# A change to a kernel

A Trainium2 kernel in Tile. Each change is traced through the code before it is run; then its result is given, and at the end why.

## The inputs

From the reference program:

~~~python
D_MODEL = 1024
BATCH = 1
SEQ = 256
DEPTH = 1
CHUNK = 64
N_META = 16
D_MIX = D_MODEL
A_WIDTH = D_MIX // 2
A_HEAD_DIM = 64
A_HEADS = A_WIDTH // (2 * A_HEAD_DIM)
B_WIDTH = D_MIX - A_WIDTH
B_KEY_DIM = 128
B_VAL_DIM = 128
B_HEADS = B_WIDTH // B_VAL_DIM
ROPE_THETA = 10000.0
Q_BLOCK = 128
A_QK = A_HEADS * 2 * A_HEAD_DIM
A_V = A_HEADS * 2 * A_HEAD_DIM
B_QF = B_HEADS * B_KEY_DIM
B_IG = B_HEADS * B_VAL_DIM
IN_SPLITS = (A_QK, A_QK, A_V, B_QF, B_QF, B_IG, B_IG)
D_IN = A_QK * 2 + A_V + B_QF * 2 + B_IG * 2
N_EXPERTS = 32
TOP_K = 4
D_EXPERT = D_MODEL
SWIGLU_ALPHA = 1.702
SWIGLU_LIMIT = 7.0
EXPERT_BLOCK = 256
DEEPNORM_ALPHA = (2 * DEPTH) ** 0.25
DEEPNORM_BETA = (8 * DEPTH) ** -0.25
LN_EPS = 1e-5
RMS_EPS = 1e-5
kernel_name = 'hybrid_diffattn_hgrn2_moe_block'
_drawn_inputs = setup_inputs
def setup_inputs(seed: int = 0) -> dict:
    key = jax.random.key(seed)
    ks = jax.random.split(key, 24)
    f32 = jnp.float32
    nrm = lambda k, s: jax.random.normal(k, s, f32)
    return {
        'x': nrm(ks[0], (BATCH, SEQ, D_MODEL)),
        'meta_tokens': nrm(ks[1], (N_META, D_MODEL)),
        'ln_emb_g': 1.0 + 0.02 * nrm(ks[2], (D_MODEL,)),
        'ln_emb_b': 0.02 * nrm(ks[3], (D_MODEL,)),
        'w_in': nrm(ks[4], (DEPTH, D_MODEL, D_IN)) * D_MODEL ** -0.5,
        'lambda_q1': 0.1 * nrm(ks[5], (DEPTH, A_HEAD_DIM)),
        'lambda_k1': 0.1 * nrm(ks[6], (DEPTH, A_HEAD_DIM)),
        'lambda_q2': 0.1 * nrm(ks[7], (DEPTH, A_HEAD_DIM)),
        'lambda_k2': 0.1 * nrm(ks[8], (DEPTH, A_HEAD_DIM)),
        'subln_g': 1.0 + 0.02 * nrm(ks[9], (DEPTH, 2 * A_HEAD_DIM)),
        'hgrn_lb_table': 0.5 * nrm(ks[10], (DEPTH + 1, B_QF)),
        'hgrn_norm_g': 1.0 + 0.02 * nrm(ks[11], (DEPTH, B_VAL_DIM)),
        'w_out': nrm(ks[12], (DEPTH, D_MIX, D_MODEL)) * (D_MIX ** -0.5) * DEEPNORM_BETA,
        'ln1_g': 1.0 + 0.02 * nrm(ks[13], (DEPTH, D_MODEL)),
        'ln1_b': 0.02 * nrm(ks[14], (DEPTH, D_MODEL)),
        'w_router': nrm(ks[15], (DEPTH, D_MODEL, N_EXPERTS)) * D_MODEL ** -0.5,
        'b_router': 0.01 * nrm(ks[16], (DEPTH, N_EXPERTS)),
        'w_gate_up': nrm(ks[17], (DEPTH, N_EXPERTS, D_MODEL, 2 * D_EXPERT)) * D_MODEL ** -0.5,
        'b_gate_up': 0.01 * nrm(ks[18], (DEPTH, N_EXPERTS, 2 * D_EXPERT)),
        'w_down': nrm(ks[19], (DEPTH, N_EXPERTS, D_EXPERT, D_MODEL)) * (D_EXPERT ** -0.5) * DEEPNORM_BETA,
        'b_down': 0.01 * nrm(ks[20], (DEPTH, N_EXPERTS, D_MODEL)),
        'ln2_g': 1.0 + 0.02 * nrm(ks[21], (DEPTH, D_MODEL)),
        'ln2_b': 0.02 * nrm(ks[22], (DEPTH, D_MODEL)),
    }
def setup_inputs(seed=0):
    import zlib
    import numpy as np
    out = dict(_drawn_inputs(seed))
    spreads = {}
    factors = {'lambda_q1': 8.0,
     'subln_g': 3.368,
     'hgrn_lb_table': 2.848,
     'hgrn_norm_g': 4.573,
     'b_router': 3.047,
     'b_gate_up': 8.0,
     'b_down': 8.0,
     'ln2_g': 2.745,
     'ln2_b': 2.828}
    for name, (base, spread) in spreads.items():
        noise = np.random.default_rng([zlib.crc32(name.encode()), seed]).standard_normal(out[name].shape)
        drawn = base * np.exp(spread * noise) if base else spread * noise
        out[name] = jnp.asarray(drawn.astype(out[name].dtype))
    for name, factor in factors.items():
        out[name] = (out[name] * factor).astype(out[name].dtype)
    return out
~~~

## The kernel

This version passes the check below. Parts that the changes do not touch are left out, as marked.

~~~python
import math
from contextlib import ExitStack
import numpy as np
import concourse.bacc as bacc
import concourse.bass as bass
import concourse.tile as tile
from concourse import mybir
from concourse.bass_utils import run_bass_kernel_spmd
F32 = mybir.dt.float32
F32R = mybir.dt.float32r
I32 = mybir.dt.int32
U32 = mybir.dt.uint32
AF = mybir.ActivationFunctionType
OP = mybir.AluOpType
PSUM = mybir.MemoryType.PSUM if hasattr(mybir, "MemoryType") else bass.MemoryType.PSUM
P = 128
D = 1024
T = 256
NM = 16
L = T + NM
NE = 32
SL = 64
KT = D // P
# ... lines 24 to 38 stand in the diff
NC_VEC, NC_VEC0 = 46, 16
STEPS = """
project 0
project 1, split 3, prefetch 1, split 4
project 2, fold 0, split 5
project 3
project 4, fold 1, split 6, split 7
# ... lines 46 to 63 left out
project 23, scores 0 1, split 24, split 25, turn 0 0, scores 1 0
project 24, rope_k 3, scores 1 1, turn 0 1, split 26, split 27
project 25, turn 1 0, scores 2 0, rope_q 3
project 26, turn 1 1, begin 0, scores 2 1, values_a 0, split 28
project 27, values_a 2, out_a 0, scores 3 0, begin 1, turn 2 0, values_a 1, mix 0 0, split 29, out_a 1, scores 3 1
turn 3 0, split 30, turn 2 1, mix 0 1, norm 0, values_a 3, out_a 2, mix 0 2, norm 1, turn 3 1, mix 1 0, split 31
mix 1 1, prefetch 3, norm 2, mix 1 2, out_a 3, mix 1 3, norm 3, split 32, mix 0 3, split 33, split 34, mix 1 4
# ... lines 71 to 78 stand in the diff
    c[:, C_ID:C_ID + P] = np.eye(P)
# ... lines 80 to 92 stand in the diff
    x = np.zeros((P, NC_MIX), np.float32)
    rot = np.zeros((P, P), np.float32)
    for m in range(2):
        for j in range(32):
# ... lines 97 to 103 stand in the diff
    ang = np.concatenate([ang, ang, ang, ang], axis=1).T
    x[:, E_COS:E_COS + L] = np.cos(ang)
    x[:, E_SIN:E_SIN + L] = np.sin(ang)
    for lv, m in enumerate((1, 2, 4, 8, 16)):
        tt = np.arange(P).reshape(-1, 2, m)[:, 1].reshape(-1)
        x[:, E_MSK + lv * 64:E_MSK + lv * 64 + 64] = (
            (i[:, None] // (2 * m) == tt[None, :] // (2 * m)) & ((i[:, None] // m) % 2 == 0))
    return c, x
def build(ctx, tc, x, meta, consts_d, mixc_d, vecs_d, rows_d, win_d, wout_d, wr_d, br_d, bgu_d, bdn_d, wexp_d, out):
    nc = tc.nc
    cpool = ctx.enter_context(tc.tile_pool(name="cpool", bufs=1))
    small = ctx.enter_context(tc.tile_pool(name="small", bufs=2))
    ps = ctx.enter_context(tc.tile_pool(name="ps", bufs=2, space=bass.MemoryType.PSUM))
# ... lines 117 to 122 left out
    ring = ctx.enter_context(tc.tile_pool(name="ring", bufs=RING))
# ... lines 124 to 128 left out
    def t1(name, shape=(P, L), dt=F32):
        return cpool.tile(list(shape), dt, name=name, tag="t1", bufs=T1)
    def t4(name, shape=(P, D), dt=F32):
        return cpool.tile(list(shape), dt, name=name, tag="t4", bufs=T4)
    h = cpool.tile([P, 2, D], F32, name="h")
    con = cpool.tile([P, NC_CONST], F32, name="con")
    vec = cpool.tile([P, NC_VEC], F32, name="vec")
    mixc = pool.tile([P, NC_MIX], F32, name="mixc")
# ... lines 137 to 139 left out
    def fetch(i):
        t = pool.tile([P, 1024], F32, name="wraw", tag="raw", bufs=RAW)
# ... lines 142 to 144 left out
    def split(i):
        raw = wraw.pop(i)
        hi = wpool.tile([P, 1024], F32R, name="whi", tag="hi", bufs=SPL)
        lo = wpool.tile([P, 1024], F32R, name="wlo", tag="lo", bufs=SPL)
        nc.scalar.copy(hi, raw)
        eng = nc.gpsimd if i < 3 or i % 2 else nc.vector
        eng.tensor_tensor(lo, raw, hi.bitcast(F32), op=OP.subtract)
        parts[i] = (hi, lo)
        if i + RAW < 36:
            fetch(i + RAW)
    epst = cpool.tile([P, 1], F32, name="epst")
    nc.vector.memset(epst, EPS)
    warm = small.tile([P, 1], F32, name="warm", bufs=1)
    nc.scalar.activation(warm, epst, AF.Sqrt)
# ... lines 159 to 161 left out
            nc.sync.dma_start(h[:, a, c * 512:(c + 1) * 512], xv[:, a, c * 512:(c + 1) * 512])
    nc.scalar.dma_start(con[:, 0:P], consts_d[:, 0:P])
    nc.scalar.dma_start(vec[:, 0:NC_VEC0], vecs_d[:, 0:NC_VEC0])
    ident = con[:, C_ID:C_ID + P]
    ones = con[:, C_ONE:C_ONE + P]
    for i in range(RAW):
        fetch(i)
# ... lines 169 to 175 stand in the diff
    nc.sync.dma_start(br, br_d)
    def row_bcast(r, name):
        t = t4(name)
        nc.sync.dma_start(t, bass.AP(tensor=rows_d.tensor, offset=rows_d.offset + r * D, ap=[[0, P], [1, D]]))
        return t
    def ln_stats(src, n, nm):
        st = small.tile([P, 2, 6], F32, name="st_" + nm, tag="st", bufs=3)
        for c in range(2):
            nc.vector.bn_stats(st[:n, c, :], src[:, c * 512:(c + 1) * 512])
        mv = small.tile([P, 2], F32, name="mv_" + nm, tag="mv", bufs=3)
        nc.vector.bn_aggr(mv[:n], st[:n])
        sd = small.tile([P, 1], F32, name="sd_" + nm, tag="sd", bufs=3)
        nc.scalar.activation(sd[:n], mv[:n, 1:2], AF.Sqrt, bias=epst[:n], scale=1.0)
        rs = small.tile([P, 1], F32, name="rs_" + nm, tag="rs", bufs=3)
        nc.vector.reciprocal(rs[:n], sd[:n])
# ... lines 191 to 197 left out
    for src, n, c0 in ((hm[:, :], NM, 0), (h[:, 0, :], P, NM), (h[:, 1, :], P, NM + P)):
        mu, rs = ln_stats(src, n, "e")
        nc.vector.tensor_scalar(src, src, mu, rs, op0=OP.subtract, op1=OP.mult)
        for k in range(KT):
            nc.tensor.transpose(tb[k][:, c0:c0 + n], src[:, k * P:(k + 1) * P], ident[:n, :n])
    for k in range(KT):
        h32 = t1("h32")
        nc.scalar.activation(h32, tb[k][:, 0:L], AF.Identity, bias=vec[:, V_EB + k:V_EB + k + 1],
                             scale=vec[:, V_EG + k:V_EG + k + 1])
        nc.vector.tensor_copy(hH[:, k, :], h32)
        nc.vector.tensor_tensor(hL[k], h32, hH[:, k, :].bitcast(F32), op=OP.subtract)
    lb = cpool.tile([P, 4], F32, name="lb")
    olb = cpool.tile([P, 4], F32, name="olb")
    nlam = cpool.tile([P, 1], F32, name="nlam")
    sub8 = cpool.tile([P, 1], F32, name="sub8")
    def bounds():
        nc.sync.dma_start(vec[:, NC_VEC0:], vecs_d[:, NC_VEC0:])
        lbd = small.tile([P, 4], F32, name="lbd", bufs=1)
        nc.vector.tensor_tensor(lbd, vec[:, V_LB:V_LB + 4], vec[:, V_LB + 4:V_LB + 8], op=OP.subtract)
        nc.scalar.activation(lb, lbd, AF.Sigmoid)
        nc.vector.tensor_scalar(olb, lb, -1.0, 1.0, op0=OP.mult, op1=OP.add)
        nc.vector.tensor_scalar(sub8, vec[:, V_SUB:V_SUB + 1], 1.0 - LAM0, None, op0=OP.mult)
    def lam():
        lp = small.tile([64, 2], F32, name="lp", bufs=1)
        nc.vector.tensor_tensor(lp, vec[0:64, V_LAM:V_LAM + 2], vec[0:64, V_LAM + 2:V_LAM + 4], op=OP.mult)
        b = bank("g")
        nc.tensor.matmul(b[:, 0:2], ones[0:64, :], lp, start=True, stop=True)
        le = small.tile([P, 2], F32, name="le", bufs=1)
        nc.scalar.activation(le, b[:, 0:2], AF.Exp)
        nc.vector.scalar_tensor_tensor(nlam, le[:, 1:2], -LAM0, le[:, 0:1], op0=OP.add, op1=OP.subtract)
    def router_fold(half):
# ... lines 229 to 238 stand in the diff
        nc.tensor.matmul(b[:, 0:NE], ones[0:1, :], br, start=True, stop=True)
        for k in range(KT):
            nc.tensor.matmul(b[:, NE:2 * NE], ones, wr[:, k, :], start=(k == 0), stop=(k == KT - 1))
        nc.vector.tensor_copy(brb, b[:, 0:NE])
        nc.vector.scalar_tensor_tensor(wr, b[:, None, NE:2 * NE].to_broadcast([P, KT, NE]), -1.0 / D, wr, op0=OP.mult,
                                       op1=OP.add)
    def residual():
        eg, eb = row_bcast(0, "eg"), row_bcast(1, "eb")
        rows["g1"], rows["b1"] = row_bcast(2, "g1"), row_bcast(3, "b1")
        for a in range(2):
            nc.gpsimd.tensor_tensor(h[:, a, :], h[:, a, :], eg, op=OP.mult)
            nc.gpsimd.tensor_tensor(h[:, a, :], h[:, a, :], eb, op=OP.add)
    rc, rings = [0], []
    def chunk(src, parts=1):
        i = rc[0]
        rc[0] += 1
        j = i if i < RING + 4 else (i - RING - 4) % (RING + 3)
        if i == RING + 1:
            t = cpool.tile([P, 4096], F32, name="wchunk", tag="yacc")
        elif j < RING:
            t = ring.tile([P, 4096], F32, name="wchunk", tag="w")
        else:
            t = rings[0 if j == RING else 1].tile([P, 4096], F32, name="wchunk", tag="w")
        for j in range(parts):
            js = slice(j * 4096 // parts, (j + 1) * 4096 // parts)
            nc.sync.dma_start(t[:, js], src[:, js])
        return t
    def project(i, n, post):
        whi, wlo = parts.pop(i)
        b = bank("pj")
        for k in range(KT):
            ks = slice(k * P, (k + 1) * P)
            for j, (w, v) in enumerate(((whi, hH[:, k]), (whi, hL[k]), (wlo, hH[:, k]))):
# ... lines 272 to 300 left out
    yHL = cpool.tile([P, 2, 8, T], F32R, name="yHL", tag="yacc")
    yH, yL = yHL[:, 0], yHL[:, 1]
    def post_f(m):
        def post(b):
            s, s2 = t1("sgf"), t1("sgn")
# ... lines 306 to 338 left out
    def hg_level(lv):
# ... lines 340 to 356 left out
        if m <= 64:
# ... lines 358 to 360 left out
            st["T"] = Tn
        bv = b.rearrange("p (i t) -> p i t", t=64)
        if m <= 16:
            msk = mixc[:, E_MSK + lv * 64:E_MSK + (lv + 1) * 64].bitcast(I32)
            dst = ATv.rearrange("p i (n u m) -> p i n u m", u=2, m=m)[:, :, :, 1, :]
            nc.vector.copy_predicated(
                dst, msk.rearrange("p (n m) -> p n m", m=m)[:, None, :, :].to_broadcast([P, 8, 64 // m, m]),
                bv.rearrange("p i (n m) -> p i n m", m=m))
        elif m <= 64:
            for q in range(64 // m):
                nc.scalar.copy(ATv[q * 2 * m:q * 2 * m + m, :, q * 2 * m + m:(q + 1) * 2 * m],
                               bv[q * 2 * m:q * 2 * m + m, :, q * m:(q + 1) * m])
        else:
            nc.scalar.copy(ATx.rearrange("p h t -> p (h t)"), b)
        if m <= 8:
# ... lines 376 to 378 left out
            nc.gpsimd.tensor_tensor(Kmv[:, :, 0, :], Kmv[:, :, 0, :], Tmv[:, :, 1:2].to_broadcast([P, nbm, m]), op=OP.mult)
# ... lines 380 to 382 left out
    def hg_meta():
        for c in range(2):
            b = bank("s")
            for j in range(2):
                nc.tensor.matmul(b[0:NM, j * T:(j + 1) * T], Km[:, 2 * c + j, :], Qx[:, 2 * c + j, :],
                                 start=True, stop=True)
            nc.scalar.copy(ATm[:, 2 * c:2 * c + 2, :].rearrange("p h t -> p (h t)"), b[0:NM])
    def post_v(nm, m):
        def post(b):
            s = take(vts, "vt")
            nc.scalar.copy(s, b)
            vals[nm, m] = s
        return post
    def v_turn(nm, m):
        vx, vm = vals[nm]
        s = vals.pop((nm, m))
        c = bank("g")
        nc.tensor.transpose(c[0:NM, 0:P], s[:, 0:NM], ident)
        for a in range(2):
            nc.tensor.transpose(c[:, P + a * P:2 * P + a * P], s[:, NM + a * P:NM + (a + 1) * P], ident)
# ... lines 403 to 405 left out
    def post_r(key, n):
        def post(b):
            s = take(rss, "rs")
            nc.scalar.copy(s[:, 0:n], b)
            rp[key] = s
        return post
    def rope(key, dst, m, n):
        s = rp.pop(key)
        c = bank("g")
        nc.tensor.matmul(c[:, 0:n], mixc[:, E_ROT:E_ROT + P], s[:, 0:n], start=True, stop=True)
        t = t1("rt")
        nc.vector.tensor_tensor(t[:, 0:n], c[:, 0:n], mixc[:, E_SIN + L - n:E_SIN + L], op=OP.mult)
        nc.gpsimd.tensor_tensor(s[:, 0:n], s[:, 0:n], mixc[:, E_COS + L - n:E_COS + L], op=OP.mult)
        nc.vector.tensor_tensor(dst[:, m, :], s[:, 0:n], t[:, 0:n], op=OP.add)
    os = {}
    def square(row, o):
        sq = t1("sq")
        nc.scalar.activation(sq[:, 0:T], o, AF.Square)
        os[row] = (o, sq)
# ... lines 425 to 433 stand in the diff
            nc.vector.tensor_tensor(sd, sd, sg[:, row - 4, :], op=OP.mult)
            gcol = vec[:, V_HN:V_HN + 1]
        y = t1("y32")[:, 0:T]
        nc.vector.scalar_tensor_tensor(y, o, gcol, sd, op0=OP.mult, op1=OP.mult)
        nc.scalar.copy(yH[:, row, :], y)
        nc.vector.tensor_tensor(yL[:, row, :], y, yH[:, row, :].bitcast(F32), op=OP.subtract)
    aT = {}
    def scores(hh, a):
        nk = NM + P * (a + 1)
        sc = [bank("s")[:, 0:nk] for m in range(2)]
        for m in range(2):
            nc.tensor.matmul(sc[m], qT[m * 64:(m + 1) * 64, hh, a * P:(a + 1) * P],
                             kT[m * 64:(m + 1) * 64, hh, 0:nk], start=True, stop=True)
        mx = small.tile([P, 2], F32, name="mx", bufs=3)
        for m in range(2):
            nc.vector.memset(sc[m][0:64, nk - 64:nk], -1e30)
            nc.vector.tensor_reduce(mx[:, m:m + 1], sc[m], axis=mybir.AxisListType.X, op=OP.max)
        nc.vector.tensor_scalar(mx, mx, -0.125, None, op0=OP.mult)
        p = take(prs, "pr")
        z = small.tile([P, 2], F32, name="z", bufs=3)
        for m in range(2):
            nc.scalar.activation(p[:, m, 0:nk], sc[m], AF.Exp, bias=mx[:, m:m + 1], scale=0.125,
# ... lines 456 to 459 left out
        nc.vector.scalar_tensor_tensor(p[:, 0, 0:nk], p[:, 0, 0:nk], z[:, 0:1], p[:, 1, 0:nk],
                                       op0=OP.mult, op1=OP.add)
        aT[hh, a] = p
    def a_turn(hh, a):
        p = aT.pop((hh, a))
# ... lines 465 to 468 left out
        nc.tensor.transpose(c[0:NM, 0:P], p[:, 0, 0:NM], ident)
        for s in range(a + 1):
            nc.tensor.transpose(c[:, (s + 1) * P:(s + 2) * P], p[:, 0, NM + s * P:NM + (s + 1) * P], ident)
        nc.scalar.copy(aTm[:, a * P:(a + 1) * P], c[0:NM, 0:P])
        nc.scalar.copy(aT0[:, a * P:(2 * a + 1) * P], c[:, P:(a + 2) * P])
    def out_a(hh):
        aTm, aT0 = aT.pop(hh)
        va, vam = vals["a"]
        o = bank("s")[:, 0:T]
        hs = slice(hh * P, (hh + 1) * P)
        nc.tensor.matmul(o, vam[:, hs], aTm, start=True, stop=False)
        nc.tensor.matmul(o, va[:, 0, hs], aT0[:, 0:T], start=False, stop=False)
        nc.tensor.matmul(o[:, P:T], va[:, 1, hs], aT0[:, T:T + P], start=False, stop=True)
        square(hh, o)
    def out_b(hh):
        vb, vbm = vals["b"]
        o = bank("s")[:, 0:T]
# ... lines 486 to 488 left out
        nc.tensor.matmul(o[:, P:T], vb[:, 0, hs], ATx[:, hh, :], start=False, stop=False)
        nc.tensor.matmul(o[:, P:T], vb[:, 1, hs], ATd[:, hh, 1, :], start=False, stop=True)
        square(4 + hh, o)
    posts = []
    for m in range(4):
        posts += [(L, post_f(m)), (T, post_q(m))]
    posts += [(L, post_v("b", m)) for m in range(4)]
    posts += [(T, post_g(m)) for m in range(4)]
    for m in range(4):
        posts += [(T, post_r(("q", m), T)), (L, post_r(("k", m), L))]
# ... lines 499 to 529 left out
    msk = cpool.tile([P, 2, NE], F32, name="msk")
    gat = cpool.tile([P, 2, NE], F32, name="gat")
    psm = cpool.tile([P, 2, NE], F32, name="psm")
    hTs, mus = {}, {}
    def total1(a):
        ha = h[:, a, :]
        for c in range(2):
            cs = slice(c * 512, (c + 1) * 512)
            nc.vector.scalar_tensor_tensor(ha[:, cs], ha[:, cs], ALPHA, mix[a][c], op0=OP.mult, op1=OP.add)
        mus[a] = ln_stats(ha, P, "l1")
    def turn1(a):
        hTs[a] = t4("h1T", (P, KT, P))
        for c in range(2):
            b = bank("s")
            for k in range(4):
                nc.tensor.transpose(b[:, k * P:(k + 1) * P], h[:, a, (c * 4 + k) * P:(c * 4 + k + 1) * P], ident)
            nc.scalar.copy(hTs[a][:, c * 4:c * 4 + 4, :], b.rearrange("p (k t) -> p k t", t=P))
    lg = bank("g").rearrange("p (a q e) -> p a q e", a=2, q=8)
    def logits(a):
        for k in range(KT):
            nc.tensor.matmul(lg[:, a, 0:4, :], hTs[a][:, k, :], wr[:, k, None, :].to_broadcast([P, 4, NE]),
                             start=(k == 0), stop=(k == KT - 1))
    ls = small.tile([P, 2, NE], F32, name="lgs", bufs=1)
    m8 = small.tile([P, 2, 8], F32, name="m8", bufs=1)
    def choose(a):
        nc.vector.scalar_tensor_tensor(ls[:, a, :], lg[:, a, 0, :], mus[a][1], brb, op0=OP.mult, op1=OP.add)
        i8 = small.tile([P, 8], U32, name="i8")
        nc.vector.max(m8[:, a, :], ls[:, a, :])
        nc.vector.max_index(i8, m8[:, a, :], ls[:, a, :])
        f8 = small.tile([P, 8], F32, name="f8")
        nc.vector.tensor_copy(f8, i8)
        eq = small.tile([P, 4, NE], F32, name="eq", bufs=1)
        nc.vector.tensor_tensor(eq, con[:, None, C_IOTA:C_IOTA + NE].to_broadcast([P, 4, NE]),
                                f8[:, 0:4][:, :, None].to_broadcast([P, 4, NE]), op=OP.is_equal)
        nc.vector.tensor_reduce(msk[:, a, :], eq.rearrange("p j e -> p e j"), axis=mybir.AxisListType.X, op=OP.add)
    cn = bank("g")[:, 0:2 * NE].rearrange("p (a e) -> p a e", a=2)
    def position(a):
        nc.tensor.matmul(cn[:, a, :], con[:, C_TRI:C_TRI + P], msk[:, a, :], start=True, stop=(a == 0))
        if a:
            nc.tensor.matmul(cn[:, a, :], ones, msk[:, 0, :], start=False, stop=True)
        nc.vector.scalar_tensor_tensor(psm[:, a, :], cn[:, a, :], 1.0, msk[:, a, :], op0=OP.add, op1=OP.mult)
    g1, b1 = rows["g1"], rows["b1"]
    def affine(a):
        mu, rs = mus[a]
        ha = h[:, a, :]
        nmr = small.tile([P, 1], F32, name="nmr")
        nc.vector.scalar_tensor_tensor(nmr, mu, -1.0, rs, op0=OP.mult, op1=OP.mult)
        c0 = 512 if a else 0
        if a:
            nc.vector.scalar_tensor_tensor(ha[:, 0:c0], ha[:, 0:c0], mu, g1[:, 0:c0], op0=OP.subtract, op1=OP.mult)
            nc.vector.scalar_tensor_tensor(ha[:, 0:c0], ha[:, 0:c0], rs, b1[:, 0:c0], op0=OP.mult, op1=OP.add)
        nc.scalar.activation(ha[:, c0:], ha[:, c0:], AF.Identity, bias=nmr, scale=rs)
        nc.gpsimd.tensor_tensor(ha[:, c0:], ha[:, c0:], g1[:, c0:], op=OP.mult)
        nc.gpsimd.tensor_tensor(ha[:, c0:], ha[:, c0:], b1[:, c0:], op=OP.add)
    def weigh(a):
        nm = small.tile([P, 1], F32, name="nm")
        nc.vector.tensor_scalar(nm, m8[:, a, 0:1], -1.0, None, op0=OP.mult)
        ex = small.tile([P, NE], F32, name="ex")
        nc.scalar.activation(ex, ls[:, a, :], AF.Exp, bias=nm, scale=1.0)
        e4 = small.tile([P, 4], F32, name="e4")
        zz = small.tile([P, 1], F32, name="zz")
# ... lines 591 to 600 stand in the diff
        w = P // n
        nc.vector.tensor_tensor(G[:, a], con[:, None, C_IOTA1:C_IOTA1 + w].to_broadcast([P, n, w]),
                                pc[:, a, :][:, :, None].to_broadcast([P, n, w]), op=OP.is_equal)
    def gather(G, amid=None):
        XT = t4("XT", (P, KT, P))
        bs = [bank("s") for _ in range(2)]
        for a in range(2):
            if a and amid:
                amid()
            for k in range(KT):
                nc.tensor.matmul(bs[k // 4][:, k % 4 * P:(k % 4 + 1) * P], h[:, a, k * P:(k + 1) * P],
                                 G[:, a].rearrange("p n w -> p (n w)"), start=(a == 0 and k % 4 == 0),
                                 stop=(a == 1 and k % 4 == 3))
        for c in range(2):
            (nc.vector.tensor_copy if c else nc.scalar.copy)(XT[:, c * 4:(c + 1) * 4, :],
                                                             bs[c].rearrange("p (k s) -> p k s", s=P))
        return XT
    def gated(G, gc, n):
        Gg = t1("Gg", (P, 2, n, P // n))
        nc.vector.tensor_tensor(Gg, G, gc[:, :, :, None].to_broadcast([P, 2, n, P // n]), op=OP.mult)
        return Gg
    def turned(Gg):
        cb = bank("g")
        for a in range(2):
            nc.tensor.transpose(cb[:, a * P:(a + 1) * P], Gg[:, a].rearrange("p n w -> p (n w)"), ident)
        C = t1("C", (P, 2, P))
        nc.vector.tensor_copy(C, cb[:, 0:T].rearrange("p (a t) -> p a t", a=2))
        return C
    def swiglu(gu):
        g = t1("g", (P, 256))
        up = t1("up", (P, 256))
        sgm = t1("sgm", (P, 256))
        nc.vector.tensor_scalar(g, gu[:, 0:256], 7.0, None, op0=OP.min)
        nc.scalar.activation(sgm, g, AF.Sigmoid, scale=1.702)
        nc.vector.tensor_scalar(up, gu[:, 256:512], 7.0, -7.0, op0=OP.min, op1=OP.max)
        nc.vector.scalar_tensor_tensor(up, up, 1.0, g, op0=OP.add, op1=OP.mult)
        nc.vector.tensor_tensor(up, up, sgm, op=OP.mult)
        return up
    def act_turn(up):
        tr = bank("g")
        for c in range(2):
            nc.tensor.transpose(tr[:, c * P:(c + 1) * P], up[:, c * P:(c + 1) * P], ident)
# ... lines 643 to 648 stand in the diff
                if p == q:
# ... lines 650 to 658 stand in the diff
                    for ab in range(2):
                        nc.tensor.matmul(gu[ab * 64:(ab + 1) * 64, :], X[:, kh * 4 + k, u * SL:(u + 1) * SL],
                                         wv[:, k, ab * 512:(ab + 1) * 512], start=False, stop=(kh == 1 and k == 3))
                if half and kh == 0:
                    half()
                then(pp * 2 + kh)
            return swiglu(gu)
        def down(c):
            wv = w(4 + c).rearrange("p (f c) -> p f c", f=KT)
            for f in range(KT):
                if len(aTs) == f // 4:
                    aTs.append(act_turn(ups[1]))
                for ab in range(2):
                    nc.tensor.matmul(dn[c][ab * 64:(ab + 1) * 64, 0:256],
                                     aTs[f // 4][:, f % 2, f // 2 % 2 * 64:f // 2 % 2 * 64 + 64],
                                     wv[:, f, ab * 256:(ab + 1) * 256], start=(f == 0), stop=(f == KT - 1))
                if c == 1 and f == 1:
                    then(6)
            for ab in range(2):
                nc.scalar.copy(
                    Y[u * 64:(u + 1) * 64, c * 512 + ab * 256:c * 512 + (ab + 1) * 256],
                    dn[c][ab * 64:(ab + 1) * 64, 0:256])
# ... lines 681 to 683 left out
        then(4)
# ... lines 685 to 688 left out
        then(5)
        down(1)
    def expert128(X, Y, w, sel, amid=()):
        def then(p):
            for q, f in amid:
                if p == q:
                    f()
# ... lines 696 to 702 stand in the diff
                    for k in range(4):
                        nc.tensor.matmul(gus[ab], X[:, kh * 4 + k, :], wv[:, k, ab * 512:(ab + 1) * 512],
                                         start=False, stop=(kh == 1 and k == 3))
                then(pp * 2 + kh)
            return [swiglu(g) for g in gus]
        def down(c):
            wv = w(4 + c).rearrange("p (f c) -> p f c", f=KT)
            for f in range(KT):
                nc.tensor.matmul(dn[c], aT[f // 2][:, f % 2, :], wv[:, f, :], start=(f == 0), stop=(f == KT - 1))
            (nc.vector.tensor_copy if c else nc.scalar.copy)(Y[:, c * 512:(c + 1) * 512], dn[c])
        ups = gate_up(0)
        ups += gate_up(1)
        aT = [act_turn(v) for v in ups[0:2]]
        then(4)
        aT += [act_turn(v) for v in ups[2:4]]
        dn = [bank("pj") for _ in range(2)]
        down(0)
        then(5)
        down(1)
    def expert32(X, Y, u, w, sel, amid=()):
        def then(p):
            for q, f in amid:
                if p == q:
# ... lines 726 to 733 stand in the diff
                for q in range(4):
# ... lines 735 to 741 stand in the diff
        dn = bank("pj")
        wv = [w(4 + c).rearrange("p (f c) -> p f c", f=KT) for c in range(2)]
        for f in range(KT):
            for q in range(4):
                nc.tensor.matmul(dn[q * 32:(q + 1) * 32, 0:256], at[:, f % 2, f // 2 * 32:(f // 2 + 1) * 32],
                                 wv[q // 2][:, f, q % 2 * 256:(q % 2 + 1) * 256], start=(f == 0), stop=(f == KT - 1))
            if f == 3:
                then(5)
        for q in range(4):
            nc.scalar.copy(Y[us, q * 256:(q + 1) * 256], dn[q * 32:(q + 1) * 32, 0:256])
    def spread(q):
        row = late["both"][:, 2 + q, :]
        for c in range(2):
            b = bank("s")
            nc.tensor.matmul(b, ones[0:1, :], row[0:1, c * 512:(c + 1) * 512], start=True, stop=True)
            nc.scalar.copy(row[:, c * 512:(c + 1) * 512], b)
    def combine(C, Y):
        acc = late["both"]
        for a in range(2):
            for c in range(2):
                cs = slice(c * 512, (c + 1) * 512)
                o = bank("s")
                nc.tensor.matmul(o, C[:, a, :], Y[:, cs], start=True, stop=True)
                nc.vector.tensor_tensor(acc[:, a, cs], acc[:, a, cs], o, op=OP.add)
    def dynamic(e6, parts=1):
        return lambda i: chunk(wexp_d[bass.ds(e6 + i, 1)].rearrange("a p c -> p (a c)"), parts if i > 2 else 1)
    def weights(r, parts=1):
        if r < NS:
            return lambda i: pre[r * 6 + i] if r * 6 + i < len(pre) else chunk(wexp_d[r * 6 + i])
        return dynamic(nc.sync.value_load(ordi[0:1, r:r + 1], min_val=0, max_val=(NE - 1) * 6), parts)
# ... lines 772 to 781 stand in the diff
            for q in range(4):
                nc.tensor.matmul(b[q * NE:(q + 1) * NE, 0:1], msk[:, a, :], ones[:, 0:1], start=(a == 0), stop=(a == 1))
        for a in range(2):
            nc.tensor.matmul(b[:, NE:2 * NE], ones, msk[:, a, :], start=(a == 0), stop=(a == 1))
        nc.vector.tensor_copy(cc, b[:, 0:1])
        kc = small.tile([P, 1], F32, name="kc", bufs=1)
        nc.vector.scalar_tensor_tensor(kc, cc, float(NE), con[:, C_KC:C_KC + 1], op0=OP.mult, op1=OP.add)
        kr = small.tile([P, NE], F32, name="kr", bufs=1)
        nc.vector.scalar_tensor_tensor(kr, b[:, NE:2 * NE], float(NE), con[:, C_KR:C_KR + NE], op0=OP.mult, op1=OP.add)
        rk = small.tile([P, 1], F32, name="rk", bufs=1)
        nc.vector.tensor_scalar(kr, kr, kc, 0.0, op0=OP.is_gt, op1=OP.add, accum_out=rk)
        nc.vector.tensor_scalar(perm, con[:, C_IOTA:C_IOTA + NE], rk, None, op0=OP.is_equal)
    def places():
        b = bank("g")
        nc.tensor.matmul(b[0:1, 0:NE], con[0:NE, C_KC + 1:C_KC + 2], perm[0:NE, :], start=True, stop=True)
        nc.tensor.matmul(b[0:1, NE:2 * NE], cc[0:NE, :], perm[0:NE, :], start=True, stop=True)
        ordf = small.tile([1, 65], F32, name="ordf", bufs=1)
        nc.vector.tensor_copy(ordf[:, 0:NE], b[0:1, 0:NE])
        nc.vector.tensor_tensor(ordf[:, NE:2 * NE], b[0:1, NE:2 * NE], con[0:1, C_CAP:C_CAP + NE], op=OP.is_gt)
# ... lines 801 to 803 left out
    def gates_turn():
        late["bdn"] = t4("bdn", (NE, D))
        nc.scalar.dma_start(late["bdn"], bdn_d)
        late["gT"] = gT = t1("gT", (NE, T))
        for a in range(2):
            gt = bank("g")
            nc.tensor.transpose(gt[0:NE, 0:P], gat[:, a, :], ident)
            nc.scalar.copy(gT[:, a * P:(a + 1) * P], gt[0:NE, 0:P])
    def places_turn():
        late["pT"] = pT = t1("pT", (NE, 2, P))
        for a in range(2):
            b = bank("g")
            nc.tensor.transpose(b[0:NE, 0:P], psm[:, a, :], ident)
# ... lines 817 to 832 stand in the diff
            nc.scalar.dma_start(late["both"][0:1, 2 + q, :], rows_d[4 + q:5 + q, :])
        acc, bdn, gT = late["both"], late.pop("bdn"), late.pop("gT")
        for a in range(2):
            for c in range(2):
                cs = slice(c * 512, (c + 1) * 512)
                b = bank("s")
                nc.tensor.matmul(b, gT[:, a * P:(a + 1) * P], bdn[:, cs], start=True, stop=True)
                nc.vector.scalar_tensor_tensor(acc[:, a, cs], h[:, a, cs], ALPHA, b, op0=OP.mult, op1=OP.add)
# ... lines 841 to 852 left out
    G = t1("G", (P, 2, 2, SL))
    hot1(G, psm[:, :, 0:2], 2, 0)
    XT = gather(G, lambda: (position(1), hot1(G, psm[:, :, 0:2], 2, 1)))
    ranks()
    total, Cs, Ys, Gs = {}, {}, {}, {}
    coming = {0: XT}
    def one_hots(i):
        us = slice(UNITS[i][0], UNITS[i][0] + len(UNITS[i]))
        Gs[i] = hot(psms[:, :, us], len(UNITS[i]))
        coming[i] = gather(Gs[i])
    def slot_gates(i):
        us = slice(UNITS[i][0], UNITS[i][0] + len(UNITS[i]))
        Cs[i] = turned(gated(Gs[i], gats[:, :, us], len(UNITS[i])))
    def weigh_first():
        for a in range(2):
            weigh(a)
        Gs[0] = gated(G, gat[:, :, 0:2], 2)
    def turn_first():
        gates_turn()
        Cs[0] = turned(Gs[0])
    def begin_total():
        for a in range(2):
            total[a] = [bank("s") for _ in range(2)]
            for c in range(2):
                nc.tensor.matmul(total[a][c], ident, late["both"][:, a, c * 512:(c + 1) * 512], start=True, stop=False)
# ... lines 878 to 883 stand in the diff
        Ys[i] = t4("Y")
        for u, r in enumerate(unit):
            amid = []
            if u == 0 and i:
                amid.append((4, lambda: combine(Cs.pop(i - 1), Ys.pop(i - 1))))
            if u == 0 and i == end:
                amid.append((5, begin_total))
            if u and i == end:
                amid.append((6, lambda: end_total(0)))
            if i in (end - 2, end - 1) and u == len(unit) - 1:
                amid.append((3, lambda: spread(i - end + 2)))
            if i == 0:
                amid += ([(0, places), (0, weigh_first), (1, turn_first), (2, places_turn), (3, sort)] if u == 0 else
# ... lines 897 to 906 stand in the diff
                expert64(XT, Ys[i], u, weights(r, 4 if i == end and u else 1), sel, amid)
            else:
                expert128(XT, Ys[i], weights(r), sel, amid)
    end_total(1)
    ov = out.rearrange("(a p) d -> p a d", p=P)
    acc = late["both"]
    def finish(src):
        g2, b2 = acc[:, 2, :], acc[:, 3, :]
        st = small.tile([P, 2, 2, 6], F32, name="st_l2", bufs=1)
        mv = small.tile([P, 2, 2], F32, name="mv_l2", bufs=1)
        rs = small.tile([P, 2], F32, name="rs_l2", bufs=1)
        nmr = small.tile([P, 2], F32, name="nmr_l2", bufs=1)
        for c in range(2):
            for a in range(2):
                nc.vector.bn_stats(st[:, a, c, :], src(a, c))
                if c:
                    nc.vector.bn_aggr(mv[:, a, :], st[:, a])
                    nc.scalar.activation(rs[:, a:a + 1], mv[:, a, 1:2], AF.Sqrt, bias=epst, scale=1.0)
        res = [t4("res") for _ in range(2)]
# ... lines 926 to 928 left out
        for a in range(2):
            nc.scalar.activation(res[a][:, 0:512], src(a, 0), AF.Identity, bias=nmr[:, a:a + 1], scale=rs[:, a:a + 1])
        for a in range(2):
            f0, f1 = res[a][:, 0:512], res[a][:, 512:1024]
            nc.vector.scalar_tensor_tensor(f1, src(a, 1), mv[:, a, 0:1], g2[:, 512:1024], op0=OP.subtract, op1=OP.mult)
            nc.vector.scalar_tensor_tensor(f1, f1, rs[:, a:a + 1], b2[:, 512:1024], op0=OP.mult, op1=OP.add)
            eng = nc.vector if a else nc.gpsimd
            eng.tensor_tensor(f0, f0, g2[:, 0:512], op=OP.mult)
            eng.tensor_tensor(f0, f0, b2[:, 0:512], op=OP.add)
# ... lines 938 to 940 left out
    for a in range(2):
        for c in range(2):
            nc.scalar.copy(acc[:, a, c * 512:(c + 1) * 512], total[a][c])
    order.close()
    anyv = nc.values_load(ordi[0:1, 64:65], min_val=0, max_val=1)
    with tc.If(anyv > 0):
        with tc.For_i(0, NE, 1) as r:
            ovr = nc.values_load(ordi[0:1, bass.ds(r + NE, 1)], min_val=0, max_val=1)
# ... lines 949 to 965 stand in the diff
    f = lambda a: np.ascontiguousarray(np.asarray(a))
    x = f(i["x"]).reshape(T, D)
    vec = np.zeros((P, NC_VEC), np.float32)
    vec[:, V_EG:V_EG + 8] = f(i["ln_emb_g"]).reshape(8, P).T
    vec[:, V_EB:V_EB + 8] = f(i["ln_emb_b"]).reshape(8, P).T
    vec[:, V_SUB] = f(i["subln_g"])[0]
    vec[:, V_HN] = f(i["hgrn_norm_g"])[0]
    vec[:, V_LB:V_LB + 8] = f(i["hgrn_lb_table"]).reshape(8, P).T
    vec[:, V_G1:V_G1 + 8] = f(i["ln1_g"])[0].reshape(8, P).T
    vec[:, V_B1:V_B1 + 8] = f(i["ln1_b"])[0].reshape(8, P).T
    vec[0:64, V_LAM:V_LAM + 4] = np.stack([f(i[k])[0] for k in ("lambda_q1", "lambda_q2", "lambda_k1", "lambda_k2")], 1)
    rows = np.stack([f(i["ln_emb_g"]), f(i["ln_emb_b"]), f(i["ln1_g"])[0], f(i["ln1_b"])[0], f(i["ln2_g"])[0],
                     f(i["ln2_b"])[0]])
    win = f(i["w_in"])[0].reshape(8, P, 28, P).transpose(2, 1, 0, 3).reshape(28, P, 1024)[PIECES]
# ... lines 980 to 986 stand in the diff
                    .transpose(0, 4, 1, 3, 2, 5, 7, 6).reshape(NE, 4, P, 4096))
    wexp[:, 4:6] = f(i["w_down"])[0].reshape(NE, 8, P, 2, 512).transpose(0, 3, 2, 1, 4).reshape(NE, 2, P, 4096)
    cc, xc = constants()
    return dict(x=x, meta=f(i["meta_tokens"]), consts=cc, mixc=xc, vecs=vec, rows=rows, win=win, wout=wout, wr=wr,
                br=br, bgu=bgu, bdn=bdn, wexp=wexp.reshape(NE * 6, P, 4096))
def kernel(**inputs):
    nc = bacc.Bacc("TRN2", target_bir_lowering=False, num_devices=1)
    arrays, args = {}, []
    for name, a in layouts(inputs).items():
        a = np.ascontiguousarray(a)
        arrays["in_" + name] = a
        args.append(nc.dram_tensor("in_" + name, a.shape, mybir.dt.from_np(a.dtype), kind="ExternalInput").ap())
    out = nc.dram_tensor("out_0", (T, D), F32, kind="ExternalOutput").ap()
# ... lines 1000 to 1002 left out
    return r.results[0]["out_0"].reshape(1, T, D)
~~~

## The check

Each version is built for the chip and then run in the instruction-level simulator with its race detector on. The run must end, and the outputs must be finite and agree with the reference within bounds. A version can fail by a data race, a semaphore race, a deadlock, NaN or inf, wrong values, a read of memory that it has not written, or a refusal by the build. The simulator fills memory that was never written with NaN and refuses most reads of bytes that still belong to an earlier tile. Tile gives a tile its slot at its first write; tiles of one tag take their slots in the order in which the code first writes them, while other ready work may be reordered; a deadlock over slots is found when the kernel is built.

## Change 1, to the kernel above

~~~diff
--- before.py
+++ after.py
@@ -24,15 +24,16 @@
 ALPHA = 2.0 ** 0.25
 LAM0 = 0.8 - 0.6 * math.exp(0.0)
 EPS = 1e-5
-RING, RAW, SPL, T1, T4 = 6, 4, 3, 10, 4
+RING, RAW, SPL, T1, T4 = 6, 4, 3, 9, 4
 PIECES = ([j for m in range(4) for j in (16 + m, 12 + m)] + [20, 21, 22, 23, 24, 25, 26, 27]
           + [j for m in range(4) for j in (m, 4 + m)] + [8, 9, 10, 11])
 HEADS = [4, 5, 6, 7, 0, 1, 2, 3]
 C_ID, C_TRI, C_ONE, C_IOTA, C_IOTA1 = 0, 128, 256, 384, 416
-C_KC = C_IOTA1 + 256
-C_KR, C_GRP, C_CAP = C_KC + 2, C_KC + 2 + NE, C_KC + 6 + NE
+C_KC = C_IOTA1 + P
+C_KR, C_GRP, C_SEL = C_KC + 2, C_KC + 2 + NE, C_KC + 4 + NE
+C_CAP = C_SEL + 2 * 2
 NC_CONST = C_CAP + NE
-E_ROT, E_AVG, E_COS = 0, 128, 256
+E_ROT, E_COS = 0, 128
 E_SIN, E_MSK = E_COS + L, E_COS + 2 * L
 NC_MIX = E_MSK + 5 * 64
 V_EG, V_EB, V_SUB, V_HN, V_LB, V_LAM, V_G1, V_B1 = 0, 8, 16, 17, 18, 26, 30, 38
@@ -71,8 +72,8 @@
 mix 0 4, split 35, close, prefetch 1, mix 0 5, mix 1 5, mix 0 6, mix 0 7, mix 1 6
 """
 NS = 2
-UNITS = [(0, 1), (28, 29, 30, 31), (2,), (18, 19), (16, 17), (24, 25, 26, 27), (3,), (14, 15), (4,), (20, 21, 22, 23),
-         (5,), (12, 13), (10, 11), (8, 9), (6, 7)]
+UNITS = [(0, 1), (28, 29, 30, 31), (2,), (18, 19), (16, 17), (3,), (14, 15), (24, 25, 26, 27), (4,), (12, 13), (10, 11),
+         (5,), (8, 9), (20, 21, 22, 23), (6, 7)]
 def constants():
     c = np.zeros((P, NC_CONST), np.float32)
     i = np.arange(P)
@@ -80,13 +81,16 @@
     c[:, C_TRI:C_TRI + P] = i[:, None] < i[None, :]
     c[:, C_ONE:C_ONE + P] = 1.0
     c[:, C_IOTA:C_IOTA + NE] = np.arange(NE)
-    c[:, C_IOTA1:C_IOTA1 + 256] = np.arange(1, 257)
+    c[:, C_IOTA1:C_IOTA1 + P] = np.arange(1, P + 1)
     e = np.arange(NE)
     key = np.where(e < NS, 1e6 - e, NE - 1 - e)
     c[:, C_KC] = key[i % NE]
     c[:, C_KC + 1] = 6 * (i % NE)
     c[:, C_KR:C_KR + NE] = key
-    c[:, C_GRP:C_GRP + 4] = i[:, None] // NE == np.arange(4)
+    for j in range(2):
+        c[:, C_GRP + j] = i // NE % 2 == j
+        for r in range(NS):
+            c[:, C_SEL + j * NS + r] = (i // NE % 2 == j) & (i % NE == r)
     for unit in UNITS:
         for r in unit:
             c[:, C_CAP + r] = P // len(unit)
@@ -97,7 +101,6 @@
             rot[m * 64 + j, m * 64 + 32 + j] = -1.0
             rot[m * 64 + 32 + j, m * 64 + j] = 1.0
     x[:, E_ROT:E_ROT + P] = rot.T
-    x[:, E_AVG:E_AVG + P] = 1.0 / P
     pos = np.arange(L, dtype=np.float32)
     inv = (1.0 / (np.float32(10000.0) ** (np.arange(0, 64, 2, dtype=np.float32) / np.float32(64)))).astype(np.float32)
     ang = (pos[:, None] * inv[None, :]).astype(np.float32)
@@ -169,7 +172,7 @@
     wr = cpool.tile([P, KT, NE], F32, name="wr")
     br = cpool.tile([1, NE], F32, name="br")
     brb = cpool.tile([P, NE], F32, name="brb")
-    bgu = cpool.tile([P, 512], F32, name="bgu")
+    bgu = cpool.tile([P, 2, 512], F32R, name="bgu")
     rows = {}
     nc.sync.dma_start(con[:, P:], consts_d[:, P:])
     nc.sync.dma_start(wr, wr_d)
@@ -229,10 +232,13 @@
         b = bank("g")
         if half == 0:
             nc.sync.dma_start(mixc, mixc_d)
-            nc.sync.dma_start(bgu, bgu_d)
             for k in range(KT):
                 nc.tensor.matmul(b[0:1, 0:NE], vec[:, V_B1 + k:V_B1 + k + 1], wr[:, k, :], start=(k == 0),
                                  stop=(k == KT - 1))
+            braw = t4("braw", (P, 2, 512))
+            nc.sync.dma_start(braw, bgu_d)
+            nc.scalar.copy(bgu, braw)
+            nc.gpsimd.tensor_tensor(bgu[64:P], braw[64:P], bgu[64:P].bitcast(F32), op=OP.subtract)
             nc.vector.tensor_tensor(br, b[0:1, 0:NE], br, op=OP.add)
             nc.vector.tensor_tensor(wr, wr, vec[:, V_G1:V_G1 + 8][:, :, None].to_broadcast([P, KT, NE]), op=OP.mult)
             return
@@ -425,9 +431,9 @@
     def fin(row):
         o, sq = os.pop(row)
         c = bank("g")
-        nc.tensor.matmul(c[:, 0:T], mixc[:, E_AVG:E_AVG + P], sq[:, 0:T], start=True, stop=True)
+        nc.tensor.matmul(c[:, 0:T], ones, sq[:, 0:T], start=True, stop=True)
         sd = t1("sdr")[:, 0:T]
-        nc.scalar.activation(sd, c[:, 0:T], AF.Sqrt, bias=epst, scale=1.0)
+        nc.scalar.activation(sd, c[:, 0:T], AF.Sqrt, bias=epst, scale=1.0 / P)
         nc.vector.reciprocal(sd, sd)
         gcol = sub8
         if row >= 4:
@@ -591,10 +597,10 @@
         nc.scalar.activation(e4, m8[:, a, 0:4], AF.Exp, bias=nm, scale=1.0, accum_out=zz)
         nc.vector.reciprocal(zz, zz)
         nc.vector.scalar_tensor_tensor(gat[:, a, :], ex, zz, msk[:, a, :], op0=OP.mult, op1=OP.mult)
-    def hot(pc, n, base=0):
+    def hot(pc, n):
         w = P // n
         G = t1("G", (P, 2, n, w))
-        nc.vector.tensor_tensor(G, con[:, None, None, C_IOTA1 + base:C_IOTA1 + base + w].to_broadcast([P, 2, n, w]),
+        nc.vector.tensor_tensor(G, con[:, None, None, C_IOTA1:C_IOTA1 + w].to_broadcast([P, 2, n, w]),
                                 pc[:, :, :, None].to_broadcast([P, 2, n, w]), op=OP.is_equal)
         return G
     def hot1(G, pc, n, a):
@@ -643,6 +649,12 @@
         at = t1("at", (P, 2, P))
         nc.vector.tensor_copy(at, tr[:, 0:256].rearrange("p (c s) -> p c s", c=2))
         return at
+    def bias_of(src, n):
+        t = t1("sel", (P, 256), F32R)
+        k = 6 if n == 4 else 2
+        src = src[:, 2:4] if k == 2 and src.shape[1] == 6 else src
+        nc.gpsimd.tensor_copy(t[:, 0:k * P // n].rearrange("p (j w) -> p j w", j=k), src.to_broadcast([P, k, P // n]))
+        return t[:, 0:k * P // n]
     def expert64(X, Y, u, w, sel, amid=()):
         def then(p):
             for q, f in amid:
@@ -650,9 +662,7 @@
                     f()
         def gate_up(pp, half=None):
             gu = bank("pj")
-            for ab in range(2):
-                nc.tensor.matmul(gu[ab * 64:(ab + 1) * 64, :], sel(pp * 2 + ab).to_broadcast([P, SL]), bgu,
-                                 start=True, stop=False)
+            nc.tensor.matmul(gu, sel, bgu[:, pp], start=True, stop=False)
             for kh in range(2):
                 wv = w(pp * 2 + kh).rearrange("p (k c) -> p k c", k=4)
                 for k in range(4):
@@ -696,7 +706,7 @@
         def gate_up(pp):
             gus = [bank("s" if pp else "pj") for _ in range(2)]
             for ab in range(2):
-                nc.tensor.matmul(gus[ab], sel(pp * 2 + ab).to_broadcast([P, P]), bgu, start=True, stop=False)
+                nc.tensor.matmul(gus[ab], sel[:, ab * P:(ab + 1) * P], bgu[:, pp], start=True, stop=False)
             for kh in range(2):
                 wv = w(pp * 2 + kh).rearrange("p (k c) -> p k c", k=4)
                 for ab in range(2):
@@ -726,8 +736,8 @@
                     f()
         us = slice(u * 32, (u + 1) * 32)
         gu = bank("pj")
-        for q in range(4):
-            nc.tensor.matmul(gu[q * 32:(q + 1) * 32, :], sel(q).to_broadcast([P, 32]), bgu, start=True, stop=False)
+        for pp in range(2):
+            nc.tensor.matmul(gu, sel[:, 64 - 64 * pp:192 - 64 * pp], bgu[:, pp], start=(pp == 0), stop=False)
         for kh in range(2):
             wv = [w(pp * 2 + kh).rearrange("p (k c) -> p k c", k=4) for pp in range(2)]
             for k in range(4):
@@ -735,7 +745,8 @@
                     nc.tensor.matmul(gu[q * 32:(q + 1) * 32, :], X[:, kh * 4 + k, us],
                                      wv[q // 2][:, k, q % 2 * 512:(q % 2 + 1) * 512], start=False,
                                      stop=(kh == 1 and k == 3))
-            then(kh)
+            then(kh * 2)
+            then(kh * 2 + 1)
         up = swiglu(gu)
         then(4)
         at = act_turn(up)
@@ -772,10 +783,9 @@
     perm = small.tile([P, NE], F32, name="perm", bufs=1)
     cc = small.tile([P, 1], F32, name="cc", bufs=1)
     ordi = cpool.tile([1, 65], I32, name="ordi")
-    sels = cpool.tile([P, 4, NE], F32, name="sels")
+    sels = cpool.tile([P, 6, NE], F32, name="sels")
     psms = cpool.tile([P, 2, NE], F32, name="psms")
     gats = cpool.tile([P, 2, NE], F32, name="gats")
-    gatx = cpool.tile([P, 2, NE], F32, name="gatx")
     def ranks():
         b = bank("g")
         for a in range(2):
@@ -817,16 +827,15 @@
             nc.scalar.copy(pT[:, a, :], b[0:NE, 0:P])
     def sort():
         pT, gT = late.pop("pT"), late["gT"]
-        for q in range(4):
-            nc.vector.tensor_scalar(sels[:, q, :], perm, con[:, C_GRP + q:C_GRP + q + 1], None, op0=OP.mult)
+        for q in range(6):
+            nc.vector.tensor_scalar(sels[:, q, :], perm, con[:, C_GRP + q - 2:C_GRP + q - 1] if 2 <= q < 4 else 0.0, None,
+                                    op0=OP.mult)
         for a in range(2):
             b = bank("g")
             nc.tensor.matmul(b[:, 0:NE], pT[:, a, :], perm[0:NE, :], start=True, stop=True)
             nc.tensor.matmul(b[:, NE:2 * NE], gT[:, a * P:(a + 1) * P], perm[0:NE, :], start=True, stop=True)
             nc.vector.tensor_copy(psms[:, a, :], b[:, 0:NE])
             nc.vector.tensor_copy(gats[:, a, :], b[:, NE:2 * NE])
-        nc.vector.tensor_tensor(gatx, psms, con[:, None, C_CAP:C_CAP + NE].to_broadcast([P, 2, NE]), op=OP.is_gt)
-        nc.vector.tensor_tensor(gatx, gatx, gats, op=OP.mult)
     def begin_acc():
         late["both"] = cpool.tile([P, 4, D], F32, name="acc", tag="yacc")
         for q in range(2):
@@ -878,6 +887,12 @@
     def end_total(c):
         for a in range(2):
             nc.tensor.matmul(total[a][c], Cs[end][:, a, :], Ys[end][:, c * 512:(c + 1) * 512], start=False, stop=True)
+    chosen = {}
+    def choose_bias(i, r):
+        src = con[:, C_SEL:C_SEL + 2 * NS].rearrange("p (j r) -> p j r", j=2) if r < NS else sels
+        chosen[r] = bias_of(src[:, :, r:r + 1], len(UNITS[i]))
+    line = [(i, r) for i, unit in enumerate(UNITS) for r in unit]
+    choose_bias(*line.pop(0))
     end = len(UNITS) - 1
     for i, unit in enumerate(UNITS):
         XT = coming.pop(i)
@@ -897,10 +912,10 @@
                          [(2, begin_acc)])
             if u == len(unit) - 1 and i < end:
                 amid += [(4, lambda: one_hots(i + 1)), (5, lambda: slot_gates(i + 1))]
-            if i == 0:
-                sel = lambda q: ident[:, q * NE + r:q * NE + r + 1]
-            else:
-                sel = lambda q: sels[:, q, r:r + 1]
+            sel = chosen.pop(r)
+            if line:
+                j, q = line.pop(0)
+                choose_bias(j, q)
             if len(unit) == 4:
                 expert32(XT, Ys[i], u, weights(r), sel, amid)
             elif len(unit) == 2:
@@ -949,17 +964,20 @@
             with tc.If(ovr > 0):
                 pc = small.tile([P, 2, 1], F32, name="pc", bufs=1)
                 gc = small.tile([P, 2, 1], F32, name="gc", bufs=1)
-                sc = small.tile([P, 4, 1], F32, name="sc", bufs=1)
+                sc = small.tile([P, 6, 1], F32, name="sc", bufs=1)
                 nc.vector.tensor_copy(pc, psms[:, :, bass.ds(r, 1)])
-                nc.vector.tensor_copy(gc, gatx[:, :, bass.ds(r, 1)])
+                nc.vector.tensor_tensor(gc, pc, con[:, None, bass.ds(r + C_CAP, 1)].to_broadcast([P, 2, 1]), op=OP.is_gt)
+                nc.vector.tensor_tensor(gc, gc, gats[:, :, bass.ds(r, 1)], op=OP.mult)
                 nc.vector.tensor_copy(sc, sels[:, :, bass.ds(r, 1)])
                 e6 = nc.sync.value_load(ordi[0:1, bass.ds(r, 1)], min_val=0, max_val=(NE - 1) * 6)
                 for base in (0, P):
-                    G = hot(pc, 1, base)
+                    if base:
+                        nc.vector.tensor_scalar(pc, pc, float(-base), None, op0=OP.add)
+                    G = hot(pc, 1)
                     XT = gather(G)
                     C = turned(gated(G, gc, 1))
                     Y = t4("Y")
-                    expert128(XT, Y, dynamic(e6), lambda q: sc[:, q, :])
+                    expert128(XT, Y, dynamic(e6), bias_of(sc, 1))
                     combine(C, Y)
         finish(lambda a, c: acc[:, a, c * 512:(c + 1) * 512])
 def layouts(i):
@@ -980,7 +998,7 @@
     wout = f(i["w_out"])[0].reshape(8, P, 1024)[HEADS]
     wr = f(i["w_router"])[0].reshape(8, P, NE).transpose(1, 0, 2)
     br = f(i["b_router"])[0].reshape(1, NE)
-    bgu = f(i["b_gate_up"])[0].reshape(NE, 4, 256, 2).transpose(1, 0, 3, 2).reshape(P, 512)
+    bgu = np.tile(f(i["b_gate_up"])[0].reshape(NE, 2, 2, 256, 2).transpose(2, 0, 1, 4, 3).reshape(64, 2, 512), (2, 1, 1))
     bdn = f(i["b_down"])[0]
     wexp = np.empty((NE, 6, P, 4096), np.float32)
     wexp[:, 0:4] = (f(i["w_gate_up"])[0].reshape(NE, 2, 4, P, 2, 2, 256, 2)
~~~

### Trace

1. Hunks in order.
 - Constants: T1 10→9; `C_IOTA1` block 256→128 columns; `C_GRP` 4→2; new `C_SEL` (4 columns); `E_AVG` dropped. UNITS reordered.
 - `bgu` becomes [P,2,512] F32R, filled in `router_fold(0)` through a t4 tile `braw`.
 - `fin` averages with `ones` and scale 1/P.
 - `hot` loses `base`; new `bias_of` (tag t1).
 - expert64/128/32 take the bias from `sel` and `bgu[:, pp]`; expert32's `then` numbering changes.
 - `sels` goes to 6 columns, `gatx` is removed, `choose_bias` runs one expert ahead.
 - The overflow loop and the host layout of `b_gate_up` change.

2. Constant columns. C_KC = 416+128 = 544, key 544, 6e at 545, C_KR 546..577, C_GRP 578..579, C_SEL 580..583, C_CAP 584..615. No overlap. The widest iota read is `w = P // n` ≤ 128, so 128 columns suffice. `con[:, P:]` is still loaded whole. mixc: E_COS = 128 after the rotation matrix, and E_SIN and E_MSK follow from it.

3. `fin`. Is the mean still a mean? `ones` sums the 128 squares and the activation computes sqrt(sum/128 + eps). Equal to the old form, with `ones` among columns loaded early.

4. Host bias layout. `reshape(NE,2,2,256,2)` is (e, pp, ab, c, glu); the transpose gives (ab, e, pp, glu, c), so partition ab*32+e holds pp rows of 512. The tile to 128 repeats it. `nc.scalar.copy(bgu, braw)` puts the rounded value everywhere; `bgu[64:P]` is then raw minus rounded. Partitions 0–63 are high parts, 64–127 low parts. Both inputs of the GpSimd subtract start at partition 64 in SBUF, and the in-place output is element for element. `split` already writes an F32R `lo` on either engine the same way, so the dtype form is known from this kernel.

5. `braw` in the t4 tag. Four slots; in the printed code the other early users are eg, eb, g1, b1. Can braw block? Its readers are one copy and one subtract, neither waiting on a later t4 tile; eg and eb end after the GpSimd passes over h. Whichever of fold 0 and residual is traced first, the fifth tile waits only on earlier work.

6. Selector values, n=2: `[P,2,1]` broadcast to [P,2,64], giving column j*64+w = 1 where i//32%2 == j and the expert matches. Output rows 0–63 get ab=0, 64–127 get ab=1, each high plus low. This fits `gu[ab * 64:(ab + 1) * 64, :]`. n=1: 256 columns, `sel[:, ab * P:(ab + 1) * P]`. n=4: k=6, 192 columns: zero, zero, g0, g1, zero, zero, 32 wide each. pp=0 takes 64:192 = g0,g1,0,0; pp=1 takes 0:128 = 0,0,g0,g1. Rows q=0..3 receive (pp,ab) = (0,0),(0,1),(1,0),(1,1), matching `wv[q // 2]` and `q % 2`.

7. Source shape for each call. r<2 uses con as [P,2,2], giving shape[1]=2 and no slice. Later n=2 or n=1 uses sels, shape[1]=6, cut by `src[:, 2:4]`. `sc` is [P,6,1] and is cut likewise. perm is valid on all 128 partitions because the counts are repeated in four quadrants. Only the written columns of the tile are returned.

8. PSUM flags. The bias matmul with start=True covers all four quadrants and 512 columns, so the bits are cleared and set everywhere; in expert32 the pp=1 bias has start=False and adds, with zeros for the other rows. Data matmuls have start=False into subranges of the bank. The Trainium skill's PSUM page states that a matmul without `first_mm` adds where the bit is set; nothing here opens a second group in the same bank.

9. Are sels written before read? Line order: (0,0) before the loop, (0,1) at the first trip, both from con. At r=1 (1,28) is chosen; `sort` ran as `(3, sort)` inside expert64 for r=0, where gate_up(1), kh=1 calls then(3). The write is traced first, and the semaphores follow from the tile accesses.

10. expert32's `then`. Unit end-1 = 13 is now (20..23); `(3, spread(1))` needs point 3, which `then(kh * 2 + 1)` at kh=1 calls. Unit 12 is (8,9), expert64, which has it. The lambdas run within their own trip, so i is right. `j, q` are not read by any lambda.

11. Tag t1 with 9 slots and added sel tiles: does any point need ten? First unit: G, sel0, sel1 = 3; Gg 4; gT and C give 5, then 4; swiglu adds 3, making 7. Second expert: gT, C0, sel1, sel28 + 3 = 7.
 Worst, an expert128 unit such as (2,): C(1), C(2), sel, next sel = 4. First swiglu 7, leaving 5; second 8, leaving 6. gate_up(1) makes the last read of sel, leaving 5; third 8, leaving 6: two Cs, next sel, three ups. Fourth: 6+3 = 9. It fits exactly.
 Then four ups + 3 = 7, and at makes 8, then 7. At then(4) combine goes first and frees C(1), G brings it to 7; two more at reach 8. Then Gg 8, G ends, C(3) 8. Overflow holds one C and one sel, hence fewer.

12. t1 in the mixing phase with 9. Printed users are sgf, sgn, sq, sdr, y32, rt; from the visible steps about two sq wait for their norm. Lines 306–356 and the early steps are left out, so this peak cannot be formed.

13. Overflow. Old: iota offset by 128. New: pc minus 128 against 1..128, the same match; unselected 0 becomes -128 and never matches. gc is computed from pc before the shift, as pc > cap times gate, replacing gatx. `bass.ds(r + C_CAP, 1)` stays within con, up to 615.

14. Space. bgu +2048, t1 −1088, con −504, sels +256, gatx −256, mixc −512 (in `pool`). Before padding, net −56 while pool lives, +456 after; the total cannot be formed from the printed lines, and growth is small.

15. Weighing. No fault follows from the printed lines. The riskiest new access is the `sel` tile in the shrunken t1 tag, closed by the count of exactly 9 at the fourth swiglu of expert128. What remains is the unseen t1 peak in the mixing phase and slot deadlock from it. The forecast is a pass.

Verdict before the run: it passes the check (chance of passing: 80 in 100).

### Result

The version passed the check. It also gave the right result on a Trainium2 chip.

## Why change 1 passed

A near version read memory that it had not written, or went out of bounds:

~~~text
RuntimeError: Attempt to read data for sbuf tensor acc_2276 (id: 306) accessed memory that's potentially conflicting with
  - wchunk_1896 (line 263, 
~~~

From that version to this one:

~~~diff
--- before.py
+++ after.py
@@ -746,5 +746,6 @@
                                      wv[q // 2][:, k, q % 2 * 512:(q % 2 + 1) * 512], start=False,
                                      stop=(kh == 1 and k == 3))
-            then(kh)
+            then(kh * 2)
+            then(kh * 2 + 1)
         up = swiglu(gu)
         then(4)
~~~

The easiest place to break was the new `UNITS` order. `end` is 14, so unit 13, `(20, 21, 22, 23)`, must carry `(3, lambda: spread(i - end + 2))`, and a unit of four runs in `expert32`. There point 3 is reached only through `then(kh * 2 + 1)` at kh = 1.

In the near version `then(kh)` calls only points 0 and 1, followed by 4 and 5, so `spread(1)` is silently skipped. The DMA into `late["both"][0:1, 2 + q, :]` fills partition 0 only; `spread` writes the row across the partitions. `finish` then reads `g2, b2 = acc[:, 2, :], acc[:, 3, :]` on all of them.

`acc` has tag "yacc", which the chunk with `i == RING + 1` also uses. The message names `acc` and `wchunk`: the unwritten part of row 3 still belongs to that chunk. The reading instruction is not named; it is likely a use of `b2` in `finish`.

Before the change units 12 and 13 were (10, 11) and (8, 9). Both ran in `expert64`, whose `then(pp * 2 + kh)` reaches point 3. The rule on stale bytes is the check's, confirmed by the message; the skipped call comes from the code.

The trace in hindsight. The forecast was right. Step 10 decided it: it placed (20..23) at unit 13 and found that `then(kh * 2 + 1)` reaches point 3. It did not follow the result of a missed call to `acc` row 3.

Recounted: the constant columns end at 615; `expert128` in unit `(2,)` peaks at 6 + 3 = 9 t1 slots; the space terms give -56 and then +456 bytes. Step 11 leaves out `pT`, which makes 5 at point 2, below the peak.

Step 12 rested on left-out lines and step 14 lacked a total; the clean build and run settle both, as well as step 15's slot deadlock. The final choice of the `sel` tile as riskiest was less apt than step 10's place.

To carry over. When a change reorders units that carry callbacks at numbered points, check for each callback that the expert routine its unit now runs in calls that number. A missed call gives no error there; for `spread` it leaves its output unwritten in a reused slot.
